# A change to a kernel

A Trainium2 kernel in Tile. Each change is traced through the code before it is run; then its result is given, and at the end why.

## The inputs

From the reference program:

~~~python
D_MODEL = 4096
BATCH = 1
SEQ = 256
DEPTH = 1
GRID_W = 64
CTX_LEN = 256
DIFF_HEADS = 8
DIFF_QK_DIM = 128
DIFF_V_DIM = 2 * DIFF_QK_DIM
DIFF_QK_W = DIFF_HEADS * 2 * DIFF_QK_DIM
DIFF_WIDTH = DIFF_HEADS * DIFF_V_DIM
RET_HEADS = 8
RET_K_DIM = 128
RET_V_DIM = 256
RET_QK_W = RET_HEADS * RET_K_DIM
RET_WIDTH = RET_HEADS * RET_V_DIM
RET_CHUNK = 128
RET_DECAY_BASE = 5.0
D_MIX = DIFF_WIDTH + RET_WIDTH
O_DQ = 0
O_DK = O_DQ + DIFF_QK_W
O_DV = O_DK + DIFF_QK_W
O_DG = O_DV + DIFF_WIDTH
O_RQ = O_DG + DIFF_WIDTH
O_RK = O_RQ + RET_QK_W
O_RV = O_RK + RET_QK_W
O_RG = O_RV + RET_WIDTH
D_IN_PROJ = O_RG + RET_WIDTH
ROPE_DIM = 128
ROPE_BASE = 10000.0
Q_BLOCK = 128
EPS = 1e-6
kernel_name = "hybrid_diffattn_retention_dit_layer"
_drawn_inputs = setup_inputs
def setup_inputs(seed: int = 0) -> dict:
    key = jax.random.key(seed)
    ks = jax.random.split(key, 20)
    f32 = jnp.float32
    D = D_MODEL
    def nrm(k, shape, s):
        return jax.random.normal(k, shape, f32) * s
    decay_sched = RET_DECAY_BASE + jnp.arange(RET_HEADS, dtype=f32)
    return {
        "x": nrm(ks[0], (BATCH, SEQ, D), 1.0),
        "c": nrm(ks[1], (BATCH, D), 1.0),
        "ctx": nrm(ks[2], (BATCH, CTX_LEN, D), 1.0),
        "c_ctx": nrm(ks[3], (D,), 1.0),
        "norm_w": 1.0 + nrm(ks[4], (DEPTH, D), 0.02),
        "ada_w": nrm(ks[5], (DEPTH, D, 3 * D), D ** -0.5),
        "ada_b": nrm(ks[6], (DEPTH, 3 * D), 0.02),
        "w_in": nrm(ks[7], (DEPTH, D, D_IN_PROJ), D ** -0.5),
        "diff_q_norm_w": 1.0 + nrm(ks[8], (DEPTH, DIFF_QK_DIM), 0.02),
        "diff_k_norm_w": 1.0 + nrm(ks[9], (DEPTH, DIFF_QK_DIM), 0.02),
        "diff_lambda_q1": nrm(ks[10], (DEPTH, DIFF_QK_DIM), 0.1),
        "diff_lambda_k1": nrm(ks[11], (DEPTH, DIFF_QK_DIM), 0.1),
        "diff_lambda_q2": nrm(ks[12], (DEPTH, DIFF_QK_DIM), 0.1),
        "diff_lambda_k2": nrm(ks[13], (DEPTH, DIFF_QK_DIM), 0.1),
        "diff_subln_w": 1.0 + nrm(ks[14], (DEPTH, DIFF_V_DIM), 0.02),
        "ret_decay_fwd": decay_sched[None] + nrm(ks[15], (DEPTH, RET_HEADS), 0.1),
        "ret_decay_bwd": decay_sched[None] + nrm(ks[16], (DEPTH, RET_HEADS), 0.1),
        "ret_norm_w": 1.0 + nrm(ks[17], (DEPTH, RET_V_DIM), 0.02),
        "w_out": nrm(ks[18], (DEPTH, D_MIX, D), D_MIX ** -0.5),
    }
def setup_inputs(seed=0):
    import zlib
    import numpy as np
    out = dict(_drawn_inputs(seed))
    spreads = {}
    factors = {'norm_w': 4.701,
     'diff_q_norm_w': 8.0,
     'diff_k_norm_w': 8.0,
     'diff_lambda_q1': 4.313,
     'diff_lambda_k1': 3.379,
     'diff_lambda_q2': 3.049,
     'diff_lambda_k2': 3.306,
     'diff_subln_w': 8.0,
     'ret_norm_w': 8.0}
    for name, (base, spread) in spreads.items():
        noise = np.random.default_rng([zlib.crc32(name.encode()), seed]).standard_normal(out[name].shape)
        drawn = base * np.exp(spread * noise) if base else spread * noise
        out[name] = __import__('jax').numpy.asarray(drawn.astype(out[name].dtype))
    for name, factor in factors.items():
        out[name] = (out[name] * factor).astype(out[name].dtype)
    return out
~~~

## The kernel

This version passes the check below. Parts that the changes do not touch are left out, as marked.

~~~python
import math
from contextlib import ExitStack, nullcontext
import numpy as np
import concourse.bass as bass
import concourse.tile as tile
from concourse import mybir
from concourse._compat import with_exitstack
F32 = mybir.dt.float32
F32R = mybir.dt.float32r
AF = mybir.ActivationFunctionType
ALU = mybir.AluOpType
AX = mybir.AxisListType
PSUM = bass.MemoryType.PSUM
DRAM = bass.MemoryType.DRAM
P = 128
D = 4096
KT = D // P
L = 256
LC = 256
HA = 8
HB = 8
DK = 128
DV = 256
O_DQ, O_DK, O_DV, O_DG = 0, 2048, 4096, 6144
O_RQ, O_RK, O_RV, O_RG = 8192, 9216, 10240, 12288
EPS = 1e-6
LAM_INIT = 0.8 - 0.6 * math.exp(-0.3 * 0)
QK_SCALE = DK ** -0.5
C_ID, C_SEL, C_J, C_COS, C_SIN, C_END = 0, 128, 130, 514, 770, 1026
CHUNKS = [1, 1] + [2] * 4
K1 = sum(CHUNKS)
LATER = [2, 4, 4, 4, 4, 4]
FILL = 0.9
T_COL = 0.457e-3
T_STEP = {2: 1.49, 4: 2.55}
LEAD = 0.3
NS = 8
ADAB = 6
RAWB = 3
SLOTS = 39
def const_table():
    t = np.zeros((P, C_END), np.float32)
    t[:, C_ID:C_ID + P] = np.eye(P, dtype=np.float32)
    t[:, C_J:C_J + 384] = np.arange(-128, 256, dtype=np.float32)[None, :] - np.arange(P, dtype=np.float32)[:, None]
    n = np.arange(L)
    row = (n // 64).astype(np.float32)
    col = (n % 64).astype(np.float32)
    inv = (np.float32(10000.0) ** (-np.arange(0, 64, 2, dtype=np.float32) / np.float32(64))).astype(np.float32)
    ar = row[:, None] * inv
    ac = col[:, None] * inv
    ang = np.concatenate([ar, ar, ac, ac], axis=-1).astype(np.float32)
    cos = np.cos(ang).astype(np.float32)
    sin = np.sin(ang).astype(np.float32)
    sgn = np.concatenate([-np.ones(32), np.ones(32), -np.ones(32), np.ones(32)]).astype(np.float32)
    sin = sin * sgn
    for r in range(2):
        t[:, C_COS + r * P:C_COS + (r + 1) * P] = cos[r * P:(r + 1) * P]
        t[:, C_SIN + r * P:C_SIN + (r + 1) * P] = sin[r * P:(r + 1) * P]
    for v in range(2):
        for r in range(4):
            t[32 * r + v, C_SEL + v] = 1.0
    return t
@with_exitstack
def hybrid_kernel(es, tc, x, c, ctx, c_ctx, norm_w, ada_w, ada_b, w_in, q_norm_w, k_norm_w,
# ... lines 65 to 72 left out
    cpool = es.enter_context(tc.tile_pool(name="consts", bufs=1, side="left"))
    wpool = es.enter_context(tc.tile_pool(name="w", bufs=2, side="left"))
    a4 = es.enter_context(tc.tile_pool(name="a4", bufs=SLOTS, side="right"))
    mmp = es.enter_context(tc.tile_pool(name="mm", bufs=6, space=PSUM))
    aux = es.enter_context(tc.tile_pool(name="aux", bufs=2, space=PSUM))
    dram = es.enter_context(tc.tile_pool(name="dram", bufs=1, space=DRAM))
    o_dram = dram.tile([HA, P, 2, L], F32, name="o_dram")
    g_dram = dram.tile([1, D], F32, name="g_dram")
    p_dram = {}
    for k in "AB":
        for h in range(8):
            for i in range(3):
                p_dram[f"{k}{h}", i] = dram.tile([P, 2, 512 if k == "A" else 384], F32, name=f"p_dram{k}{h}_{i}")
    def aux_tile(shape, name):
        return aux.tile(shape, F32, name=name, tag="aux")
    def mm_tile(name):
        return mmp.tile([P, 512], F32, name=name, tag="mm")
    tab = cpool.tile([P, C_J], F32, name="tab")
# ... lines 91 to 93 left out
    cT = cpool.tile([P, 2, KT], F32, name="cT")
    modbias = cpool.tile([P, KT, 4], F32, name="modbias")
    nwT = cpool.tile([P, KT], F32, name="nwT")
    ones = cpool.tile([P, P], F32, name="ones")
    nc.vector.memset(ones, 1.0)
    onesr = cpool.tile([P, 32], F32R, name="onesr")
    nc.scalar.copy(onesr, ones[:, 0:32])
    mhalf = cpool.tile([P, 16], F32, name="mhalf")
    nc.vector.memset(mhalf, -0.5)
    neg_lam = cpool.tile([P, 1], F32, name="neg_lam")
    lg = cpool.tile([P, 2, HB], F32, name="lg")
    lg256 = cpool.tile([P, 2, HB], F32, name="lg256")
    def transpose(out_ap, in_ap):
        nc.tensor.transpose(out_ap, in_ap, ident[:in_ap.shape[0], :in_ap.shape[0]])
    raws = [None] * (KT // 2)
    hs = [None] * KT
    def h_hi(kt, a, b):
        return hs[kt][:, 0, a:b]
    def h_lo(kt, a, b):
        return hs[kt][:, 1, a:b]
    def load_x(src, i):
        xt = a4.tile([P, 2, 512], F32, name=f"x{i}", tag="a4")
        nc.sync.dma_start(xt, src[:, i * 512:(i + 1) * 512].rearrange("(r p) n -> p r n", p=P))
        return xt
    NX = D // 512
    xts = [load_x(x, i) for i in range(NX)] + [load_x(ctx, i) for i in range(NX)]
    ada_cm = tc.tile_pool(name="ada", bufs=1, side="left")
    adap = ada_cm.__enter__()
    cpad = adap.tile([P, 2 * KT + 32], F32, name="cpad")
    class Carve:
        def __init__(self, t):
            self.t, self.o = t, 0
        def tile(self, shape, dtype, name=None):
            n = int(np.prod(shape[1:]))
            a = self.t[0:shape[0], self.o:self.o + n]
            self.o += n
            if len(shape) == 3:
                a = a.rearrange("p (a b) -> p a b", a=shape[1])
            return a if dtype == F32 else a.bitcast(dtype)
    if True:
        sp = Carve(wpool.tile([P, 512], F32, name="setup0", tag="wlo", bufs=3))
        cr = sp.tile([64, P], F32, name="cr")
        nc.scalar.dma_start(cr[0:32], c[0].rearrange("(k p) -> k p", p=P))
        nc.scalar.dma_start(cr[32:64], c_ctx.rearrange("(k p) -> k p", p=P))
        st = sp.tile([P, P], F32, name="st")
        nc.scalar.dma_start(st[0:96], ada_b[0].rearrange("(k p) -> k p", p=P))
        nc.scalar.dma_start(st[96:128], norm_w[0].rearrange("(k p) -> k p", p=P))
        ce = sp.tile([64, P], F32, name="ce")
        nc.scalar.activation(ce, cr, AF.Exp, scale=-1.0)
        nc.vector.tensor_scalar(ce, ce, 1.0, None, op0=ALU.add)
        nc.vector.reciprocal(ce, ce)
        nc.vector.tensor_tensor(cr, cr, ce, op=ALU.mult)
        pc = aux_tile([P, 64], "pc")
        transpose(pc, cr)
        nc.vector.tensor_copy(cT.rearrange("p a k -> p (a k)"), pc)
        nc.vector.memset(cpad, 0.0)
        nc.vector.tensor_copy(cpad[:, 0:2 * KT].rearrange("p (k v) -> p v k", v=2), cT)
        pb = aux_tile([P, P], "pb")
        transpose(pb, st)
        for k in range(2):
            nc.vector.tensor_copy(modbias[:, :, k], pb[:, 0:32])
            nc.vector.tensor_scalar(modbias[:, :, 2 + k], pb[:, 32:64], 1.0, None, op0=ALU.add)
        nc.vector.tensor_copy(nwT, pb[:, 96:128])
    c0s = [sum(CHUNKS[:j]) for j in range(len(CHUNKS) + 1)]
    ada_units = []
    for j, cn in enumerate(CHUNKS):
        nk = 8
        for k0 in range(0, KT, nk):
            ada_units.append((j, k0, nk))
    ada_end = [sum(1 for a in ada_units if a[0] <= j) for j in range(len(CHUNKS))]
    def ada_load(c0, cn, k0, name):
        n, m = cn * P, 4 // cn
        t = adap.tile([P, m, 2, n], F32, name=name, tag="adaw", bufs=ADAB)
        for s in range(2):
            nc.sync.dma_start(t[:, :, s], ada_w[k0 * P:(k0 + m) * P, s * D + c0 * P:s * D + c0 * P + n]
                              .rearrange("(k p) n -> p k n", p=P))
        return [t[:, k].rearrange("p s n -> p (s n)") for k in range(m)]
    class Ada:
        def __init__(self):
            self.pos = 0
            self.pa = None
            self.loaded = []
        def load(self):
            p = self.pos + len(self.loaded)
            if p >= len(ada_units):
                return
            j, u0, nk = ada_units[p]
            tiles = []
            for k0 in range(u0, u0 + nk, 4 // CHUNKS[j]):
                tiles += ada_load(c0s[j], CHUNKS[j], k0, f"ada{j}_{k0}")
            self.loaded.append(tiles)
        def unit(self):
            j, u0, nk = ada_units[self.pos]
            n = CHUNKS[j] * P
            if not self.loaded:
                self.load()
            tiles = self.loaded.pop(0)
# ... lines 191 to 194 left out
            for i, k in enumerate(range(nk - 1, -1, -1)):
                g, kt = k % 4, u0 + k
                with nullcontext() if prev is None else tc.issue_after(prev):
                    m = nc.tensor.matmul(self.pa[32 * g:32 * (g + 1), :], cpad[:, 2 * kt:2 * kt + 32], tiles[k],
                                         start=(u0 == 0 and i < 4), stop=(u0 + nk == KT and i >= nk - 4),
                                         tile_position=None)
                prev = m.ins if hasattr(m, "ins") else m
# ... lines 202 to 204 left out
        def finish(self, j):
            cn = CHUNKS[j]
            n = cn * P
            ms = adap.tile([P, 2 * n], F32, name=f"ms{j}", tag="hm")
            nc.scalar.copy(ms, self.pa)
            pm = aux_tile([P, cn, 4], f"pm{j}")
            for k in range(cn):
                for s in range(2):
                    nc.tensor.matmul(pm[:, k, 2 * s:2 * s + 2], ms[:, s * n + k * P:s * n + (k + 1) * P], sel,
                                     start=True, stop=True)
            modulate(c0s[j], cn, pm)
    def modulate(k0, cn, pm):
        md = adap.tile([P, cn, 4], F32, name=f"md{k0}", tag="md")
        nc.vector.tensor_tensor(md, pm, modbias[:, k0:k0 + cn, :], op=ALU.add)
        nc.vector.tensor_tensor(md[:, :, 2:4], md[:, :, 2:4],
                                nwT[:, k0:k0 + cn].unsqueeze(2).broadcast_to([P, cn, 2]), op=ALU.mult)
        for k in range(cn):
            kt = k0 + k
            raw = raws[kt // 2][:, kt % 2]
            t = adap.tile([P, 512], F32, name=f"hm{kt}", tag="hm")
            for s in range(2):
                a, b = s * 256, (s + 1) * 256
                nc.vector.scalar_tensor_tensor(t[:, a:b], raw[:, a:b], md[:, k, 2 + s:3 + s], rbc[:, a:b],
                                               op0=ALU.mult, op1=ALU.mult)
            hs[kt] = a4.tile([P, 2, 512], F32R, name=f"h{kt}", tag="a4")
            for s in range(2):
                a, b = s * 256, (s + 1) * 256
                sh = md[:, k, s:s + 1]
                nc.scalar.activation(h_hi(kt, a, b), t[:, a:b], AF.Identity, bias=sh)
                nc.vector.scalar_tensor_tensor(h_lo(kt, a, b), t[:, a:b], sh, h_hi(kt, a, b).bitcast(F32),
                                               op0=ALU.add, op1=ALU.subtract)
    class Ada2:
        def __init__(self):
            self.work = []
            c0 = K1
            for cn in LATER:
                self.work += [(c0, cn, k) for k in range(0, KT, 4 // cn)]
                c0 += cn
            self.ahead = []
            self.avail = K1
            self.credit = 0.0
            self.it = self.steps()
            self.cost = 0.0
            self.done = False
        def load(self):
            if len(self.ahead) < len(self.work):
                c0, cn, k = self.work[len(self.ahead)]
                self.ahead.append(ada_load(c0, cn, k, f"ada2_{c0}_{k}"))
        def steps(self):
            for _ in range(ADAB - 1):
                self.load()
            for i, (c0, cn, k0) in enumerate(self.work):
                n = cn * P
                if k0 == 0:
                    acc = [a4.tile([P, 2 * n], F32, name=f"acc{c0}_{v}", tag="a4") for v in range(2)]
                for k, w in enumerate(self.ahead[i]):
                    for v in range(2):
                        cv = cT[:, v, k0 + k:k0 + k + 1]
                        if k0 + k == 0:
                            nc.vector.tensor_scalar(acc[v], w, cv, None, op0=ALU.mult)
                        else:
                            nc.vector.scalar_tensor_tensor(acc[v], w, cv, acc[v], op0=ALU.mult, op1=ALU.add)
                    yield T_STEP[cn]
                self.load()
                if i + 1 == len(self.work) or self.work[i + 1][0] != c0:
                    pm = aux_tile([P, cn, 4], f"pm2_{c0}")
                    for q in range(cn):
                        for s in range(2):
                            for v in range(2):
                                nc.tensor.matmul(pm[:, q, 2 * s + v:2 * s + v + 1],
                                                 acc[v][:, s * n + q * P:s * n + (q + 1) * P], ones[:, 0:1],
                                                 start=True, stop=True)
                    modulate(c0, cn, pm)
                    self.avail = c0 + cn
                    yield cn * 2.0 + 1.0
        def spend(self, us):
            self.credit += us
            while self.credit > 0 and not self.done:
                try:
                    self.credit -= next(self.it)
                except StopIteration:
                    self.done = True
    ada = Ada()
    rbc = adap.tile([P, 512], F32, name="rbc")
    pr = aux_tile([P, 512], "pr")
    for half in range(2):
        ss = adap.tile([P, 2, NX], F32, name=f"ss{half}", tag="ss")
        for i in range(NX):
            xt = xts[half * NX + i]
            for r in range(2):
                junk = wpool.tile([P, 512], F32, name=f"junk{half}_{i}_{r}", tag="raw", bufs=RAWB)
                nc.scalar.activation(junk, xt[:, r], AF.Square, accum_out=ss[:, r, i:i + 1])
            for q in range(2):
                g = 2 * i + q
                if half == 0:
                    raws[g] = a4.tile([P, 2, 512], F32, name=f"xr{g}", tag="a4")
                pt = mm_tile(f"xT{half}_{i}_{q}")
                for k in range(2):
                    for r in range(2):
                        transpose(pt[:, (2 * k + r) * P:(2 * k + r + 1) * P], xt[:, r, (2 * q + k) * P:(2 * q + k + 1) * P])
                dst = raws[g][:, :, half * 256:half * 256 + 256]
                nc.vector.tensor_copy(dst, pt.rearrange("p (k t) -> p k t", k=2))
        rs = adap.tile([P, 2], F32, name=f"rs{half}", tag="rs", bufs=2)
        nc.vector.reduce_sum(rs, ss, axis=AX.X)
        nc.vector.tensor_scalar(rs, rs, 1.0 / D, EPS, op0=ALU.mult, op1=ALU.add)
        nc.gpsimd.tensor_tensor(rs, rs, mhalf[:, 0:2], op=ALU.pow)
        for r in range(2):
            rt = 2 * half + r
            dg = adap.tile([P, P], F32, name=f"dg{rt}", tag="hm")
            nc.vector.tensor_scalar(dg, ident, rs[:, r:r + 1], None, op0=ALU.mult)
            nc.tensor.matmul(pr[:, rt * P:(rt + 1) * P], ones, dg, start=True, stop=True)
        ada.load()
    ada.load()
    nc.scalar.copy(rbc, pr)
    def prep(w_ap, segs, kt0, nk, name):
        ncol = sum(s[1] for s in segs)
        raw = wpool.tile([P, nk, ncol], F32, name="raw" + name, tag="raw", bufs=RAWB)
        o = 0
        for off, wd in segs:
            nc.sync.dma_start(raw[:, :, o:o + wd],
                              w_ap[kt0 * P:(kt0 + nk) * P, off:off + wd].rearrange("(k p) n -> p k n", p=P))
            o += wd
        hi = wpool.tile([P, nk, ncol], F32R, name="whi" + name, tag="whi", bufs=3)
        lo = wpool.tile([P, nk, ncol], F32R, name="wlo" + name, tag="wlo", bufs=3)
        nc.scalar.copy(hi, raw)
        nc.vector.tensor_tensor(lo, raw, hi.bitcast(F32), op=ALU.subtract)
        return [(hi[:, k], lo[:, k]) for k in range(nk)]
    def mm_unit(ps, ncol, xhi, xlo, w, nk, first, last, mid):
        for k in range(nk):
            hi, lo = w[k]
            if k > 0 and mid is not None:
                mid()
            for r, pt in enumerate(ps):
                a, b = xhi(k, r), xlo(k, r)
                f = first and k == 0
                e = last and k == nk - 1
                nc.tensor.matmul(pt[:, :ncol], a, hi, start=f, stop=False)
                nc.tensor.matmul(pt[:, :ncol], a, lo, start=False, stop=False)
                nc.tensor.matmul(pt[:, :ncol], b, hi, start=False, stop=e)
    def a_segs(h):
        return ([(O_DK + 256 * h, 256), (O_DV + 256 * h, 256)], [(O_DQ + 256 * h, 256), (O_DG + 256 * h, 256)])
    def b_segs(h):
        return ([(O_RK + 128 * h, 128), (O_RV + 256 * h, 256)], [(O_RQ + 128 * h, 128), (O_RG + 256 * h, 256)])
    class Unit:
        def __init__(self, segs, kt0, nk, ps_get, name, first, last, nrt, w_ap=None, xs=None, after=None, before=None):
            self.__dict__.update(locals())
            self.w = None
        def prepare(self):
            if self.w is None:
                self.w = prep(w_in if self.w_ap is None else self.w_ap, self.segs, self.kt0, self.nk, self.name)
        def run(self, mid=None):
            self.prepare()
            if self.before is not None:
                self.before()
            ncol = sum(s[1] for s in self.segs)
# ... lines 360 to 365 left out
            mm_unit(self.ps_get(), ncol, xhi, xlo, self.w, self.nk, self.first, self.last, mid)
            if self.after is not None:
                self.after()
    def run_units(units):
        it = iter(units)
        nxt = next(it, None)
        if nxt is not None:
            nxt[0].prepare()
        while nxt is not None:
            (u, post), nxt = nxt, next(it, None)
            if nxt is not None:
                nxt[0].prepare()
            u.run()
            post()
    class Bank:
        def __init__(self, name, n):
            self.name, self.n, self.t = name, n, None
        def __call__(self):
            if self.t is None:
                self.t = [mm_tile(f"{self.name}_{i}") for i in range(self.n)]
            return self.t
    evict_flip = [0]
    def evict(dst, src):
        evict_flip[0] ^= 1
        if evict_flip[0]:
            nc.scalar.copy(dst, src)
        else:
            nc.vector.tensor_copy(dst, src)
    ring, turn = [], [0]
    def new_ring(name, n):
        ring[:] = [a4.tile([P, 1024], F32, name=f"{name}{i}", tag="a4") for i in range(n)]
    class Head:
        def __init__(self, kind, h):
            self.kind, self.h = kind, h
            self.ncol = 512 if kind == "A" else 384
            self.name = f"{kind}{h}"
            self.t = [None, None, None]
        def dst(self, rt, qg):
            i = 2 if qg else rt // 2
            if self.t[i] is None:
                if ring:
                    turn[0] = (turn[0] + 1) % len(ring)
                    self.t[i] = ring[turn[0]][:, 0:2 * self.ncol].rearrange("p (r n) -> p r n", r=2)
                else:
                    self.t[i] = a4.tile([P, 2, self.ncol], F32, name=f"kvqg{self.name}_{i}", tag="a4")
            return self.t[i][:, rt % 2, :]
    def head_units(hd, qg, ktseq, part=False, rest=False, tag=""):
        segs = a_segs(hd.h) if hd.kind == "A" else b_segs(hd.h)
# ... lines 414 to 416 left out
        def before():
            load_part(hd, qg)
        def after():
            for rt in range(nrt):
                d = hd.dst(rt, qg)
                if rest:
                    nc.vector.tensor_tensor(d, bank.t[rt][:, :hd.ncol], d, op=ALU.add)
                elif part:
                    nc.scalar.copy(d, bank.t[rt][:, :hd.ncol])
                else:
                    evict(d, bank.t[rt][:, :hd.ncol])
            if part:
                store_part(hd, qg)
        for i, (kt0, nk) in enumerate(ktseq):
            last = i == len(ktseq) - 1
            units.append(Unit(segs[qg], kt0, nk, bank, f"{hd.name}{tag}_{qg}_{kt0}", i == 0, last, nrt,
                              after=after if last else None,
                              before=before if rest and i == max(0, len(ktseq) - 4) else None))
        return units
    def load_part(hd, qg):
        for i in (2,) if qg else (0, 1):
            hd.dst(2 * i, qg)
            nc.sync.dma_start(hd.t[i], p_dram[hd.name, i])
    def store_part(hd, qg=0):
        for i in (2,) if qg else (0, 1):
            nc.scalar.dma_start(p_dram[hd.name, i], hd.t[i])
            hd.t[i] = None
    def pairs(a, b):
        r = []
        while a < b:
            n = min(2, b - a)
            r.append((a, n))
            a += n
        return r
    sheads = [Head("A", h) for h in range(NS)]
    pbank = [mm_tile(f"psP{r}") for r in range(4)]
    rot = [0]
    class SUnit:
        def __init__(self, hd, kt0, nk):
            self.hd, self.kt0, self.nk = hd, kt0, nk
            self.w = None
        def prepare(self):
            if self.w is None:
                self.w = prep(w_in, a_segs(self.hd.h)[0], self.kt0, self.nk, f"{self.hd.name}s{self.kt0}")
        def run(self, mid):
            self.prepare()
            hd, kt0, nk = self.hd, self.kt0, self.nk
            keep = hd is sheads[-1]
            for r in range(4):
                if r == 2:
# ... lines 467 to 469 left out
                else:
                    rot[0] = (rot[0] + 1) % 3
                    nm = f"ps{hd.name}s{kt0}_{r}"
                    pt = aux_tile([P, 512], nm) if rot[0] == 0 else mm_tile(nm)
                for k in range(nk):
                    kt = kt0 + k
                    hi, lo = self.w[k]
                    a, b = h_hi(kt, r * P, (r + 1) * P), h_lo(kt, r * P, (r + 1) * P)
                    f = k == 0 if not keep else kt == 0
                    e = k == nk - 1 if not keep else kt == K1 - 1
                    nc.tensor.matmul(pt, a, hi, start=f, stop=False)
                    nc.tensor.matmul(pt, a, lo, start=False, stop=False)
                    nc.tensor.matmul(pt, b, hi, start=False, stop=e)
                if not keep:
                    d = hd.dst(r, 0)
                    if kt0 == 0:
                        evict(d, pt)
                    else:
                        nc.vector.tensor_tensor(d, pt, d, op=ALU.add)
    per_chunk = []
    for j, cn in enumerate(CHUNKS):
        per_chunk.append([SUnit(hd, kt0, nk) for kt0, nk in pairs(c0s[j], c0s[j] + cn) for hd in sheads])
    def ada_to(f):
        j = min(int(f), len(CHUNKS))
        a = ada_end[j - 1] if j > 0 else 0
        if j < len(CHUNKS):
            a += int((f - j) * (ada_end[j] - a))
        while ada.pos < a:
            ada.unit()
    ada2 = Ada2()
    allu = [(j, i, len(us), u) for j, us in enumerate(per_chunk) for i, u in enumerate(us)]
    for idx, (j, i, n, u) in enumerate(allu):
        ada_to(j + 1 + i / n + LEAD)
        u.prepare()
        if idx + 1 < len(allu):
            allu[idx + 1][3].prepare()
        u.run(mid=lambda: ada_to(j + 1 + (i + 0.5) / n + LEAD))
        if ada.pos == len(ada_units):
            ada2.spend(0.3)
    heads = {f"A{h}": hd for h, hd in enumerate(sheads)}
    for h in range(NS, HA):
        heads[f"A{h}"] = Head("A", h)
    for h in range(HB):
        heads[f"B{h}"] = Head("B", h)
    for hd in sheads[:-1]:
        store_part(hd)
    for r in range(4):
        nc.scalar.copy(sheads[-1].dst(r, 0), pbank[r])
    store_part(sheads[-1])
    kdone = {(nm, qg): K1 if nm[0] == "A" and not qg else 0 for nm in heads for qg in range(2)}
    def first_parts():
        items = [(f"B{h}", 0) for h in range(HB)] + [(f"A{h}", 1) for h in range(HA)] + [(f"B{h}", 1) for h in range(HB)]
        for nm, qg in items + [(f"A{h}", 0) for h in range(HA)]:
            hd = heads[nm]
            a, b = kdone[nm, qg], ada2.avail
            if a < b and not (a > 0 and ada2.done):
                kdone[nm, qg] = b
                nrt = 2 if qg else 4
                spare = FILL * 2 * 3 * nrt * hd.ncol * T_COL - (0.2 + 2 * hd.ncol * 1.05e-3)
                for u in head_units(hd, qg, pairs(a, b), part=True, rest=a > 0, tag=f"p{a}"):
                    yield u, lambda spare=spare: ada2.spend(spare)
    new_ring("ring", 4)
    run_units(first_parts())
    while not ada2.done:
        ada2.spend(1.0)
    ada_cm.__exit__(None, None, None)
    c2_cm = tc.tile_pool(name="consts2", bufs=1, side="left")
    c2 = c2_cm.__enter__()
    tab2 = c2.tile([P, C_END - C_J], F32, name="tab2")
    J = tab2[:, 0:384]
    cosp = tab2[:, C_COS - C_J:C_COS - C_J + 256].rearrange("p (r d) -> p r d", r=2)
    sinp = tab2[:, C_SIN - C_J:C_SIN - C_J + 256].rearrange("p (r d) -> p r d", r=2)
    subln = c2.tile([P, DV], F32, name="subln")
    retnw = c2.tile([P, DV], F32, name="retnw")
    nc.scalar.dma_start(tab2, ctab[:, C_J:C_END])
    nc.scalar.dma_start(subln, subln_w[0].partition_broadcast(P))
    nc.scalar.dma_start(retnw, ret_norm_w[0].partition_broadcast(P))
    nc.vector.tensor_scalar(subln, subln, 0.5 * (1.0 - LAM_INIT), None, op0=ALU.mult)
    nc.vector.tensor_scalar(retnw, retnw, 0.5, None, op0=ALU.mult)
    sp = Carve(wpool.tile([P, 512], F32, name="setup2", tag="raw", bufs=RAWB))
    dec = sp.tile([P, 2, HB], F32, name="dec")
    nc.scalar.dma_start(dec[:, 0], dec_f[0].partition_broadcast(P))
    nc.scalar.dma_start(dec[:, 1], dec_b[0].partition_broadcast(P))
    dflat = dec.rearrange("p a h -> p (a h)")
    n16 = 2 * HB
    two = sp.tile([P, n16], F32, name="two")
    nc.vector.memset(two, 2.0)
    e = sp.tile([P, n16], F32, name="e")
    nc.vector.tensor_scalar(e, dflat, -1.0, None, op0=ALU.mult)
    nc.gpsimd.tensor_tensor(e, two, e, op=ALU.pow)
    z = sp.tile([P, n16], F32, name="z")
    nc.vector.tensor_scalar(z, e, -1.0, 2.0, op0=ALU.mult, op1=ALU.add)
    nc.vector.reciprocal(z, z)
    nc.vector.tensor_tensor(z, z, e, op=ALU.mult)
    z2 = sp.tile([P, n16], F32, name="z2")
    nc.vector.tensor_tensor(z2, z, z, op=ALU.mult)
    acc = sp.tile([P, n16], F32, name="acc")
    nc.vector.memset(acc, 1.0 / 19.0)
    for k in range(17, 0, -2):
        nc.vector.tensor_tensor(acc, acc, z2, op=ALU.mult)
        nc.vector.tensor_scalar(acc, acc, 1.0 / k, None, op0=ALU.add)
    nc.vector.tensor_tensor(acc, acc, z, op=ALU.mult)
    nc.vector.tensor_scalar(acc, acc, -2.0, None, op0=ALU.mult)
    lnv = sp.tile([P, n16], F32, name="lnv")
    nc.vector.tensor_scalar(lnv, e, -1.0, 1.0, op0=ALU.mult, op1=ALU.add)
    nc.scalar.activation(lnv, lnv, AF.Ln)
    small = sp.tile([P, n16], mybir.dt.uint32, name="small")
    nc.vector.tensor_scalar(small, e, 0.5, None, op0=ALU.is_le)
    lgf = lg.rearrange("p a h -> p (a h)")
    nc.vector.select(lgf, small, acc, lnv)
    nc.vector.tensor_scalar(lg256.rearrange("p a h -> p (a h)"), lgf, 256.0, None, op0=ALU.mult)
    sp = Carve(wpool.tile([P, 1024], F32, name="setup1", tag="raw", bufs=RAWB))
    lv = sp.tile([P, 4, DK], F32, name="lv")
    for i, a in enumerate((lq1, lk1, lq2, lk2)):
        nc.scalar.dma_start(lv[:, i], a[0].partition_broadcast(P))
    ls = sp.tile([P, 2], F32, name="ls")
    lp = sp.tile([P, 2, DK], F32, name="lp")
# ... lines 587 to 589 left out
    nc.scalar.activation(ls, ls, AF.Exp)
    nc.vector.tensor_tensor(neg_lam, ls[:, 1:2], ls[:, 0:1], op=ALU.subtract)
    nc.vector.tensor_scalar(neg_lam, neg_lam, -LAM_INIT, None, op0=ALU.add)
    atA_cm = tc.tile_pool(name="attA", bufs=1, side="left")
    at = atA_cm.__enter__()
    wk_b = at.tile([P, DK], F32, name="wk_b")
    wq_b = at.tile([P, DK], F32, name="wq_b")
    nc.scalar.dma_start(wk_b, k_norm_w[0].partition_broadcast(P))
    nc.scalar.dma_start(wq_b, q_norm_w[0].partition_broadcast(P))
    def rope_maps(t, pool, name):
        d = t[:, :, 0:256]
        t1 = pool.tile([P, 2, 2, DK], F32, name="t1" + name, tag="p1")
# ... lines 602 to 609 left out
        nc.vector.tensor_tensor(d4, d4, cosp.unsqueeze(2).broadcast_to([P, 2, 2, DK]), op=ALU.mult)
        nc.vector.tensor_tensor(d4, d4, t1, op=ALU.add)
    def split(hi, lo, src):
        nc.scalar.copy(hi, src)
        nc.vector.tensor_tensor(lo, src, hi.bitcast(F32), op=ALU.subtract)
    def mm3(out_, a, b, start, stop):
        nc.tensor.matmul(out_, a[:, 0], b[:, 0], start=start, stop=False)
        nc.tensor.matmul(out_, a[:, 0], b[:, 1], start=False, stop=False)
        nc.tensor.matmul(out_, a[:, 1], b[:, 0], start=False, stop=stop)
    def silu_gate(g, pool, name):
        eg = pool.tile([P, DV], F32, name="eg" + name, tag="t0")
        nc.scalar.activation(eg, g, AF.Tanh, scale=0.5)
        nc.vector.scalar_tensor_tensor(g, eg, 1.0, g, op0=ALU.add, op1=ALU.mult)
    def attA(hd):
        h = hd.h
        n = hd.name
        kvL, kvC, qg = hd.t
        ss = at.tile([P, 12], F32, name="ss" + n, tag="ss", bufs=2)
        jk = at.tile([P, DK], F32, name="jk" + n, tag="t0")
# ... lines 629 to 632 left out
        rs = at.tile([P, 12], F32, name="rs" + n, tag="rs", bufs=2)
        nc.vector.tensor_scalar(rs, ss, 1.0 / DK, EPS, op0=ALU.mult, op1=ALU.add)
        nc.gpsimd.tensor_tensor(rs, rs, mhalf[:, 0:12], op=ALU.pow)
        qs = at.tile([P, 4], F32, name="qs" + n, tag="qs", bufs=2)
# ... lines 637 to 650 left out
        stt = [at.tile([P, 8], F32, name=f"st{n}{qt}", tag=f"st{qt}", bufs=2) for qt in range(2)]
        for r in range(2):
            silu_gate(qg[:, r, 256:512], at, f"{n}{r}")
        for m in range(2):
# ... lines 655 to 657 left out
            kT = at.tile([P, 2, 512], F32R, name=f"kT{n}_{m}", tag="f4", bufs=2)
# ... lines 659 to 662 left out
            qT = at.tile([P, 2, L], F32R, name=f"qT{n}_{m}", tag="qT")
# ... lines 664 to 670 left out
            for qt in range(2):
# ... lines 672 to 674 left out
                p_ = at.tile([P, 512], F32, name=f"p{n}{qt}{m}", tag=f"p{m}", bufs=2 - m)
# ... lines 676 to 678 left out
                else:
                    nc.vector.reciprocal(st[:, 0:2], st[:, 4:6])
                    nc.vector.scalar_tensor_tensor(st[:, 2:3], st[:, 4:5], st[:, 1:2], neg_lam, op0=ALU.mult, op1=ALU.mult)
                    nc.vector.scalar_tensor_tensor(pa[qt], p_, st[:, 2:3], pa[qt], op0=ALU.mult, op1=ALU.add)
            yield
        yield
        po = aux_tile([P, 2, DV], f"po{n}")
        for half in range(2):
            kv = (kvL, kvC)[half]
            vv = at.tile([P, 2, 2, DV], F32R, name=f"vv{n}{half}", tag="f4", bufs=2)
# ... lines 689 to 691 left out
            for i in range(2):
                for qt in range(2):
                    k0 = (2 * half + i) * P
                    transpose(pt[:, i, qt * P:(qt + 1) * P], pa[qt][:, k0:k0 + P])
            aT = at.tile([P, 2, 2, L], F32R, name=f"aT{n}{half}", tag="f4", bufs=2)
            split(aT[:, 0], aT[:, 1], pt)
            yield
            for qt in range(2):
                for i in range(2):
                    mm3(po[:, qt], aT[:, :, i, qt * P:(qt + 1) * P], vv[:, :, i], half == 0 and i == 0 and qt == 0, half == 1 and i == 1 and qt == 1)
        yield
        for qt in range(2):
            st = stt[qt]
            tt = at.tile([P, DV], F32, name=f"jk2{n}{qt}", tag="t0")
            nc.scalar.activation(tt, po[:, qt], AF.Square, scale=st[:, 0:1], accum_out=st[:, 6:7])
            nc.vector.tensor_scalar(st[:, 6:7], st[:, 6:7], 1.0 / DV, EPS, op0=ALU.mult, op1=ALU.add)
            nc.gpsimd.tensor_tensor(st[:, 7:8], st[:, 6:7], mhalf[:, 0:1], op=ALU.pow)
            nc.vector.tensor_tensor(st[:, 7:8], st[:, 7:8], st[:, 0:1], op=ALU.mult)
# ... lines 710 to 715 left out
    def store_o(ob, slot, pool, n, tag):
# ... lines 717 to 720 left out
        if slot < HA:
            oT = pool.tile([P, 2, L], F32, name="oT" + n, tag=tag, bufs=2 if tag == "x2" else 1)
            evict(oT, pt)
            nc.scalar.dma_start(o_dram[slot], oT)
        else:
            o_t[slot] = a4.tile([P, 2, 2, L], F32R, name=f"o{slot}", tag="a4")
            split(o_t[slot][:, 0], o_t[slot][:, 1], pt)
        yield
    def attB(hd, at):
        h = hd.h
        n = hd.name
        kvL, kvC, qg = hd.t
        dt0 = at.tile([P, 384], F32, name="dt0" + n, tag="x2", bufs=2)
        dt1 = at.tile([P, 384], F32, name="dt1" + n, tag="x2", bufs=2)
        dl = at.tile([P, 384], F32, name="dl" + n, tag="dl")
        dc = at.tile([P, 384], F32, name="dc" + n, tag="dc")
        lf, lb = lg[:, 0, h:h + 1], lg[:, 1, h:h + 1]
        nlb = at.tile([P, 1], F32, name="nlb" + n, tag="nlb", bufs=2)
        nc.vector.tensor_scalar(nlb, lb, -1.0, None, op0=ALU.mult)
        nc.vector.tensor_scalar(dt0, J, 0.0, lf, op0=ALU.max, op1=ALU.mult)
        nc.vector.tensor_scalar(dt1, J, 0.0, nlb, op0=ALU.min, op1=ALU.mult)
        nc.vector.tensor_tensor(dt0, dt0, dt1, op=ALU.add)
        nc.scalar.activation(dl, dt0, AF.Exp)
        yield
        nc.scalar.activation(dt1, J, AF.Exp, scale=lf, bias=lg256[:, 0, h:h + 1])
        nc.scalar.activation(dc, J, AF.Exp, scale=nlb, bias=lg256[:, 1, h:h + 1])
        nc.vector.tensor_tensor(dc, dc, dt1, op=ALU.add)
        yield
        for t, nm in ((kvL, "k"), (qg, "q")):
            t1 = at.tile([P, 2, DK], F32, name=f"rt{n}{nm}", tag="x2", bufs=2)
# ... lines 751 to 755 left out
            nc.vector.tensor_tensor(t[:, :, 0:DK], t[:, :, 0:DK], cosp, op=ALU.mult)
            nc.vector.tensor_tensor(t[:, :, 0:DK], t[:, :, 0:DK], t1, op=ALU.add)
            yield
        for r in range(2):
            silu_gate(qg[:, r, DK:DK + DV], at, f"{n}{r}")
        kT = at.tile([P, 2, 512], F32R, name="kT" + n, tag="f4", bufs=3)
        qT = at.tile([P, 2, L], F32R, name="qT" + n, tag="qT")
# ... lines 763 to 772 left out
        for half in range(2):
            dd = (dl, dc)[half]
            pt = aux_tile([P, 2, L], f"S{n}{half}")
            sf = at.tile([P, 2, L], F32, name=f"sf{n}{half}", tag="x2", bufs=2)
# ... lines 777 to 781 left out
            sd = at.tile([P, 2, 2, L], F32R, name=f"sd{n}{half}", tag="f4", bufs=3)
            split(sd[:, 0], sd[:, 1], sf)
            yield
            vv = at.tile([P, 2, 2, DV], F32R, name=f"vv{n}{half}", tag="f4", bufs=3)
# ... lines 786 to 789 left out
            for qt in range(2):
                for i in range(2):
                    mm3(po[:, qt], sd[:, :, i, qt * P:(qt + 1) * P], vv[:, :, i], half == 0 and i == 0 and qt == 0, half == 1 and i == 1 and qt == 1)
        yield
        for qt in range(2):
            st = at.tile([P, 2], F32, name=f"st{n}{qt}", tag="st", bufs=2)
            tt = at.tile([P, DV], F32, name=f"jk2{n}{qt}", tag="t0")
            nc.scalar.activation(tt, po[:, qt], AF.Square, accum_out=st[:, 0:1])
            nc.vector.tensor_scalar(st[:, 0:1], st[:, 0:1], 1.0 / DV, EPS, op0=ALU.mult, op1=ALU.add)
            nc.gpsimd.tensor_tensor(st[:, 1:2], st[:, 0:1], mhalf[:, 0:1], op=ALU.pow)
            nc.vector.scalar_tensor_tensor(tt, po[:, qt], st[:, 1:2], retnw, op0=ALU.mult, op1=ALU.mult)
            g = qg[:, qt, DK:DK + DV]
            nc.vector.tensor_tensor(g, tt, g, op=ALU.mult)
        yield
        yield from store_o(qg[:, :, DK:DK + DV], HA + h, at, n, "x2")
    GW = 1024
    GATE_STEPS = D // GW * (KT + 1)
    def gate_task():
        def load(v):
            cb, kt = divmod(v, KT)
            raw = graw[v % 3]
            nc.sync.dma_start(raw, ada_w[kt * P:(kt + 1) * P, 2 * D + cb * GW:2 * D + (cb + 1) * GW])
            return raw
        n = D // GW * KT
        graw = [a4.tile([P, GW], F32, name=f"graw{i}", tag="a4") for i in range(3)]
        ahead = [load(0), load(1)]
        for v in range(n):
            cb, kt = divmod(v, KT)
            raw = ahead.pop(0)
            if v + 2 < n:
                ahead.append(load(v + 2))
            if kt == 0:
                acc = a4.tile([P, GW], F32, name=f"gacc{cb}", tag="a4")
                nc.vector.tensor_scalar(acc, raw, cT[:, 0, kt:kt + 1], None, op0=ALU.mult)
            else:
                nc.vector.scalar_tensor_tensor(acc, raw, cT[:, 0, kt:kt + 1], acc, op0=ALU.mult, op1=ALU.add)
            yield
            if kt == KT - 1:
                ah = wpool.tile([P, GW], F32R, name=f"gah{cb}", tag="whi", bufs=3)
                al = wpool.tile([P, GW], F32R, name=f"gal{cb}", tag="wlo", bufs=3)
                split(ah, al, acc)
                gb = a4.tile([P, GW], F32, name=f"gb{cb}", tag="a4")
                nc.scalar.dma_start(gb[0:1], ada_b[0:1, 2 * D + cb * GW:2 * D + (cb + 1) * GW])
                for q in range(GW // 512):
                    pg = aux_tile([P, 512], f"pg{cb}_{q}")
                    for i, a in enumerate((ah, al)):
                        nc.tensor.matmul(pg[0:32], onesr, a[:, q * 512:(q + 1) * 512], start=i == 0, stop=i == 1)
                    nc.vector.tensor_tensor(gb[0:1, q * 512:(q + 1) * 512], pg[0:1, :], gb[0:1, q * 512:(q + 1) * 512], op=ALU.add)
                nc.scalar.dma_start(g_dram[0:1, cb * GW:(cb + 1) * GW], gb[0:1])
                yield
    tasks = []
    def bg_step():
        while tasks:
            try:
                next(tasks[0])
                return
            except StopIteration:
                tasks.pop(0)
    def bg_drain():
        while tasks:
            bg_step()
    gate = gate_task()
    new_ring("ring", 9)
    atB = [None]
    gate_due = [0.0, sum(len(pairs(a, KT)) for a in kdone.values()) - 40]
    bg_due = [0.0]
    def between(u):
        bg_due[0] += u.nk * 3 * u.nrt * sum(g[1] for g in u.segs) * T_COL / (2.8 if len(tasks) < 2 else 2.0)
        while bg_due[0] >= 1:
            bg_due[0] -= 1
            bg_step()
        gate_due[0] += GATE_STEPS / gate_due[1]
        while gate_due[0] >= 1:
            gate_due[0] -= 1
            next(gate, None)
    def to_B():
        bg_drain()
        atA_cm.__exit__(None, None, None)
        atB_cm = tc.tile_pool(name="attB", bufs=1, side="left")
        atB[:] = [atB_cm.__enter__(), atB_cm]
    def rests():
        for nm in [f"A{h}" for h in range(HA)] + [f"B{h}" for h in range(HB)]:
            hd = heads[nm]
            us = []
            for qg in range(2):
                a = kdone[nm, qg]
                if a < KT:
                    us += head_units(hd, qg, pairs(a, KT), rest=a > 0)
                else:
                    load_part(hd, qg)
            def attend(u, hd=hd):
                between(u)
                if hd.name == "B0":
                    to_B()
                tasks.append(attA(hd) if hd.kind == "A" else attB(hd, atB[0]))
# ... lines 885 to 890 left out
    def load_o(slot):
        stg = a4.tile([P, 2, L], F32, name=f"ostg{slot}", tag="a4")
        nc.sync.dma_start(stg, o_dram[slot])
        o_t[slot] = a4.tile([P, 2, 2, L], F32R, name=f"o{slot}", tag="a4")
        split(o_t[slot][:, 0], o_t[slot][:, 1], stg)
    NB = D // 512
    final_units = []
    def out_ends(nb, bank):
        t = []
        def start():
            gt = a4.tile([P, 512], F32, name=f"gt{nb}", tag="a4")
            nc.scalar.dma_start(gt, g_dram[0, nb * 512:(nb + 1) * 512].partition_broadcast(P))
            xt = a4.tile([P, 2, 512], F32, name=f"xr{nb}", tag="a4")
            nc.scalar.dma_start(xt, x[:, nb * 512:(nb + 1) * 512].rearrange("(r p) n -> p r n", p=P))
            t.extend((gt, xt))
        def end():
            gt, xt = t
            ot = a4.tile([P, 2, 512], F32, name=f"ot{nb}", tag="a4")
            for r in range(2):
                nc.vector.tensor_tensor(ot[:, r], bank.t[r], gt, op=ALU.mult)
                nc.vector.tensor_tensor(ot[:, r], ot[:, r], xt[:, r], op=ALU.add)
                nc.scalar.dma_start(out[r * P:(r + 1) * P, nb * 512:(nb + 1) * 512], ot[:, r])
        return start, end
    order = list(range(HA, HA + HB - 1)) + list(range(HA)) + [HA + HB - 1]
    for nb in range(NB):
        bank = Bank(f"psO{nb}", 2)
        start, end = out_ends(nb, bank)
        for i, s in enumerate(order):
            xs = (lambda k, r, s=s: o_t[s][:, 0, k, r * P:(r + 1) * P],
                  lambda k, r, s=s: o_t[s][:, 1, k, r * P:(r + 1) * P])
            last = i == HA + HB - 1
            final_units.append(Unit([(nb * 512, 512)], 2 * s, 2, bank, f"O{nb}_{s}", i == 0, last, 2, w_ap=w_out, xs=xs,
                                    before=start if i == 2 else None, after=end if last else None))
    def between3(i):
        if i < HA:
            load_o(i)
        if i < HA + HB - 1:
            bg_step()
            bg_step()
        if i == HA + HB - 3:
            bg_drain()
    run_units((u, lambda i=i: between3(i)) for i, u in enumerate(final_units))
    atB[1].__exit__(None, None, None)
    c2_cm.__exit__(None, None, None)
_INS = ["x", "c", "ctx", "c_ctx", "norm_w", "ada_w", "ada_b", "w_in", "diff_q_norm_w", "diff_k_norm_w",
        "diff_lambda_q1", "diff_lambda_k1", "diff_lambda_q2", "diff_lambda_k2", "diff_subln_w",
        "ret_decay_fwd", "ret_decay_bwd", "ret_norm_w", "w_out"]
_OUTS = [((1, 256, 4096), "float32")]
def kernel(**inputs):
# ... lines 940 to 944 left out
    for name, a in data:
        arrays[f"in_{name}_dram"] = a
        args.append(nc.dram_tensor(f"in_{name}_dram", a.shape, mybir.dt.from_np(a.dtype), kind="ExternalInput").ap())
    for i, (shape, dtype) in enumerate(_OUTS):
        dt = mybir.dt.from_np(np.dtype(dtype))
        args.append(nc.dram_tensor(f"out_{i}_dram", shape, dt, kind="ExternalOutput").ap())
    with tile.TileContext(nc, schedule_with_timeline_sim=True) as tc:
        hybrid_kernel(tc, *args)
    r = _run(nc, [arrays], core_ids=[0])
    return r.results[0]["out_0_dram"]
~~~

## The check

Each version is built for the chip and then run in the instruction-level simulator with its race detector on. The run must end, and the outputs must be finite and agree with the reference within bounds. A version can fail by a data race, a semaphore race, a deadlock, NaN or inf, wrong values, a read of memory that it has not written, or a refusal by the build. The simulator fills memory that was never written with NaN and refuses most reads of bytes that still belong to an earlier tile. Tile gives a tile its slot at its first write; tiles of one tag take their slots in the order in which the code first writes them, while other ready work may be reordered; a deadlock over slots is found when the kernel is built.

## Change 1, to the kernel above

~~~diff
--- before.py
+++ after.py
@@ -27,14 +27,14 @@
 LAM_INIT = 0.8 - 0.6 * math.exp(-0.3 * 0)
 QK_SCALE = DK ** -0.5
 C_ID, C_SEL, C_J, C_COS, C_SIN, C_END = 0, 128, 130, 514, 770, 1026
-CHUNKS = [1, 1] + [2] * 4
+CHUNKS = [1, 1] + [2] * 7
 K1 = sum(CHUNKS)
-LATER = [2, 4, 4, 4, 4, 4]
-FILL = 0.9
+LATER = [4, 4, 4, 4]
+FILL = 0.8
 T_COL = 0.457e-3
 T_STEP = {2: 1.49, 4: 2.55}
 LEAD = 0.3
-NS = 8
+NS = 7
 ADAB = 6
 RAWB = 3
 SLOTS = 39
@@ -516,10 +516,10 @@
     for r in range(4):
         nc.scalar.copy(sheads[-1].dst(r, 0), pbank[r])
     store_part(sheads[-1])
-    kdone = {(nm, qg): K1 if nm[0] == "A" and not qg else 0 for nm in heads for qg in range(2)}
+    kdone = {(nm, qg): K1 if heads[nm] in sheads and not qg else 0 for nm in heads for qg in range(2)}
     def first_parts():
-        items = [(f"B{h}", 0) for h in range(HB)] + [(f"A{h}", 1) for h in range(HA)] + [(f"B{h}", 1) for h in range(HB)]
-        for nm, qg in items + [(f"A{h}", 0) for h in range(HA)]:
+        items = [(f"A{h}", 0) for h in range(NS, HA)] + [(f"B{h}", 0) for h in range(HB)]
+        for nm, qg in items + [(f"A{h}", 0) for h in range(NS)]:
             hd = heads[nm]
             a, b = kdone[nm, qg], ada2.avail
             if a < b and not (a > 0 and ada2.done):
~~~

### Trace

1. The diff, hunk by hunk.
 - `CHUNKS = [1, 1] + [2] * 7`: `K1` goes from 10 to 16. This touches the `Ada` units, the `adaw` tiles, `hs`, and the `stop` index of `pbank`.
 - `LATER = [4, 4, 4, 4]`: the `Ada2` groups, `acc`, `pm2_`, `modulate`.
 - `FILL = 0.8`: only the `spare` credit given to `ada2.spend`.
 - `NS = 7`: `sheads` is A0 to A6, and A7 becomes a plain `Head`.
 - `kdone`: the `K1` entry now goes by membership in `sheads`.
 - `first_parts`: items are A7 and B0..B7 with qg 0, then A0..A6 with qg 0. All qg 1 items are gone.

2. `CHUNKS` and `LATER`: does every k-tile get covered? 1+1+7*2 = 16, and 4*4 = 16 from `c0 = K1` reaches 32. An `ada_load` tile holds m*2*n floats: 4*2*128, 2*2*256 and 1*2*512 are all 1024, so the `adaw` slot size is unchanged. `T_STEP` has key 4. `pm2_` is [P,4,4], as the old groups of 4 made it. `acc` is [P,1024], 4 KiB, one `a4` slot. Indices close.

3. `pbank` with `keep` on A6: `f` holds at kt == 0, and `e` holds at kt == 15, which is k = 1 of the last pair (14, 15). The group opens and closes once per bank. The `mm` pool has six banks, four of them `pbank`, as before. Closed.

4. `kdone` and A7: `heads["A7"]` is `Head("A", 7)`, not in `sheads`, so its entry is 0. `first_parts` takes it with a = 0, b = 16, `part=True`, `rest=False`. It writes through `hd.dst`, then `store_part` fills `p_dram["A7", 0..1]`. A later `load_part` reads those tiles, so the bytes are written first. For A0..A6 the stores after the S phase precede the loads. Closed.

5. `a4` slots in the S phase (`SLOTS` = 39, each 4 KiB). At its end: `hs` 16, `raws` 8 (k-tiles 16..31 in pairs), partial kv tiles 6*2 = 12, `acc` 2. That is 38. A6 then needs two tiles, which makes 40. Does it block? No: `store_part(hd)` for `sheads[:-1]` comes before the copies from `pbank`, and those stores depend on nothing that the copies produce. Their completion releases up to 12 slots.

6. `a4` slots in `first_parts`. `new_ring("ring", 4)` adds 4. In the last `modulate` (28..31), `acc` has already been read by the `pm2_` matmuls, so there are `hs` 32, `raws` at most 1 while h31 is written, and ring 4: 37. Before that `modulate`, `hs` 28 + `raws` 2 + `acc` 2 + ring 4 = 36. This fits 39.

7. What does the credit give? The first group costs 32*2.55 + 9 = 90.6. An A unit earns 0.8*6*4*512*0.457e-3 - 1.28, about 3.2; a B unit about 2.4. So `avail` is 16 for A7 and the first B heads, 20 for B3 to B6, 24 for B7, and about 24 to 28 for A0..A6. The exact values matter little: no item with qg = 1 is in the list, so `kdone[nm, 1]` remains 0 for all 16 heads. In the old list every (head, qg) had at least 10 k-tiles done before `rests`.

8. What does `rests` do with a = 0? `us += head_units(hd, qg, pairs(a, KT), rest=a > 0)` gives `pairs(0, 32)`: 16 units, no `before`, and `evict(d, bank.t[rt]...)` into a ring tile. Arithmetically sound: one bank accumulates all 32 k-tiles, and nothing is loaded from unwritten DRAM. The values close, but these units read `hs[0]` through `hs[31]`.

9. So how long do the `hs` tiles live? The last reader of `hs[0]` used to be in `first_parts`, since every `kdone` was at least 10; at least ten `hs` slots were free in `rests`. Now the last head, B7, has qg 1 units starting at kt0 = 0. Its unit `B7_1_0` reads h0 and h1, and its sixteenth unit reads h30 and h31. All 32 `hs` tiles therefore hold slots until near the end of `rests`. That leaves 39 - 32 = 7 slots, once the old 4-tile ring, `raws` and `acc` are released.

10. What does the rest phase ask of `a4`? `new_ring("ring", 9)` makes nine tiles. `dst` takes `ring[turn[0]]`, three turns per head, so the first three heads (A0, A1, A2) first-write all nine. The ring is cycled through B7, so each tile has later users and is not released early. `gate_task` adds `graw` 3, one `gacc` and one `gb`.
 - Old: at most 22 `hs` + 9 + 3 + 1 + 1 = 36, within 39.
 - New: 32 + 9 + 3 + 1 + 1 = 46; even the ring alone makes 41.

11. By hand, with 7 free slots. A0 takes 3 ring tiles: qg 0 through `load_part`, qg 1 through `evict`. During its units `gate_due` grows by 132 over roughly 300 units, about 0.43 per unit, so within A0's roughly 20 units `next(gate)` runs: graw0 and graw1 at the first call, gacc0, then graw2. That already makes 3 + 4 = 7. A1's first ring tile (its `load_part` through `hd.dst`) is the eighth and finds no slot.

12. Can anything free a slot then? The `graw` tiles are reused for all 128 gate loads, and `gacc0` lives until kt = 31 of its block, after which a split and `gb0` (one more slot) are required. Ring tiles are still to be used by later heads. The `hs` tiles wait for the B7 qg 1 matmuls. Those need `mm` banks, which have one tag with six slots and are first written in code order; the six banks of A1 are freed only by their evictions into ring tiles that have no slot. So the 8th tile waits on B7, and B7 waits on the 8th tile: a cycle on any schedule. Reordering ready work does not help, since the nine ring tiles alone overrun 7.

13. Could the left-out parts lift this? `run` and `head_units` are partly left out, but `h_hi`/`h_lo` index `hs[kt]`, and `hs` tiles come only from `a4` with `bufs=SLOTS`. No printed line copies them elsewhere.

14. Remaining places: `gate_due[1]` is positive (about 346 - 40), so the division holds. Background steps rise for most heads, so attention tasks likely finish no later relative to ring reuse. Neither gives an earlier fault. The fault met first is the slot cycle of step 12: the build is forecast to find a deadlock in tag `a4` during the rest phase.

Verdict before the run: it deadlocks (chance of passing: 4 in 100).

### Result

The version deadlocked.

~~~text
DeadlockException: Deadlock detected!
Tile ring4_8339 (needed by I-8822, InstDMACopy from kernel.py::439) is waiting for a slot of tag 'a4' of pool 'a4' (bufs=39); all of that tag's slots are held by gacc0_8456, graw0_8450, graw1_8451, graw2_8452, h0_574, h10_2557, h11_2565, h12_2929, h13_2937, h14_3277, h15_3285, h16_4844, h17_4852, h18_4860, h19_4868, h1_811, h20_6276, h21_6284, h22_6292, h23_6300, h24_7583, h25_7591, h26_7599, h27_7607, h28_8239, h29_8247, h2_1093, h30_8255, h31_8263, h3_1101, h4_1441, h5_1449, h6_1813, h7_1821, h8_2185, h9_2193, ring1_8336, ring2_8337, ring3_8338.
Tile psA2_0_0_9469 (needed by I-9473, InstMatmult from kernel.py::341) is waiting for a slot of tag 'mm' of pool 'mm' (bufs=6); all of that tag's slots are held by psA1_0_0_8824, psA1_0_1_8825, psA1_0_2_8826, psA1_0_3_8827, psA1_1_0_9076, psA1_1_1_9077.
Tile whiA2_0_30_9575 (needed by I-9577, InstTensorCopy from kernel.py::329) is waiting for a slot of tag 'whi' of pool 'w' (bufs=3); all of that tag's slots are held by whiA2_0_24_9442, whiA2_0_26_9463, whiA2_0_28_9529.
Tile rawA2_1_4_9735 (needed by I-9736, InstDMACopy from kernel.py::324) is waiting for a slot of tag 'raw' of pool 'w' (bufs=3); all of that tag's slots are held by rawA2_0_30_9572, rawA2_1_0_9641, rawA2_1_2_9714.
If the tiles on a line above must be live at the same time, raise bufs= for their tag or give some of them another tag.
  line 951, in kernel: with tile.TileContext(nc, schedule_with_timeline_sim=True) as tc:
~~~

## Trying a fix

Step 12 found this cycle: `ring4` is its eighth tile, behind `h0` to `h31`, three `graw`, `gacc0` and `ring1` to `ring3`, 39 in all. The shortened `items` is at fault; its qg 1 parts must return so that early `hs` tiles die before `rests`.

~~~diff
--- before.py
+++ after.py
@@ -519,5 +519,6 @@
     kdone = {(nm, qg): K1 if heads[nm] in sheads and not qg else 0 for nm in heads for qg in range(2)}
     def first_parts():
-        items = [(f"A{h}", 0) for h in range(NS, HA)] + [(f"B{h}", 0) for h in range(HB)]
+        items = [(f"A{h}", 0) for h in range(NS, HA)] + [(f"B{h}", 1) for h in range(HB)]
+        items += [(f"B{h}", 0) for h in range(HB)] + [(f"A{h}", 1) for h in range(HA)]
         for nm, qg in items + [(f"A{h}", 0) for h in range(NS)]:
             hd = heads[nm]
~~~

Every `kdone` is then at least 16, so `rests` keeps at most 16 `hs` tiles. With 9 ring, 5 gate and 7 `o` tiles that makes 37 of 39. `gate_due[1]` stays positive, near 150. The risk is attention lagging until a ring tile is overwritten: the last B heads earn only about 12 background steps each, more with two tasks queued, against an `attB` whose left-out yields are likely few. Chance of passing: 83 in 100.

The patched version passed the check.

The run confirms that the added `items` cure the slot cycle; nothing ran on a chip. The patched version takes back the dropping of qg 1 parts from `first_parts`, with their trips through `p_dram`, and keeps every other line of change 1. The forecast's 12 background steps and 150 are estimates, and its word on `attB` yields guesses at left-out lines; the pass gives neither number, and the order within `items` was not tested apart.

## Why change 1 failed

A tile keeps its slot until its last access, which the code places in the last unit that reads it, whatever head that unit belongs to; the message's list of holders bears this out. Before the change the qg 1 items in `first_parts` kept the early `hs` tiles out of the rest phase: every (head, qg) had at least 10 k-tiles done, so the first `hs` tiles had no reader left in `rests`.

On a chip. The build stops while the instructions are being ordered, so no program exists and nothing reaches a chip.

The trace in hindsight. Steps 7 to 12 decided it, and the message bears out the 7 spare slots. Two details are false. Step 10, "Old: at most 22 `hs` + 9 + 3 + 1 + 1 = 36", omits the `o{slot}` tiles that `store_o` takes from `a4`, one per finished B head, so 36 is no upper bound for the whole phase. Step 11, "graw0 and graw1 at the first call, gacc0, then graw2", has the order wrong: `load(v + 2)` precedes `gacc0`. The total of four stands. Step 13 rested on left-out lines of `Unit.run`; the message, with h0 to h31 still held, settles that point. The patched version keeps `CHUNKS`, `LATER`, `FILL`, `NS = 7` and the `kdone` test as change 1 has them, so its pass agrees with steps 2 to 4.

To carry over. When a change drops or moves work so that a tile's last read comes later, find the new last reader of each tile and add up the tag's slots in the later phase, including reused rings and background tiles.
